# A change to a kernel

A Trainium2 kernel in raw Bass. Each change is traced through the code before it is run; then its result is given, and at the end why.

## The inputs

From the reference program:

~~~python
D_MODEL = 1024
BATCH = 1
SEQ = 2048
DEPTH = 2
DEC_BATCH = 1
DEC_SEQ = 64
PAST_LEN = 2048
F32 = jnp.float32
CHUNK = 64
Q_BLOCK = 128
EPS = 1e-6
N_EVEN = (DEPTH + 1) // 2
N_ODD = DEPTH // 2
H_A = 4
DK_A = 128
DV_A = 128
CONV_W = 4
H_B = 8
Q_LORA = 384
KV_LORA = 256
D_NOPE = 64
D_ROPE = 32
DV_B = 64
ROPE_THETA = 10000.0
H_C = 8
DK_C = 128
DV_C = 128
W_A = H_A * DV_A
W_B = H_B * DV_B
W_C = H_C * DV_C
QKV_A = H_A * (2 * DK_A + DV_A)
IN_E_SPLITS = (QKV_A, H_A, H_A, W_A, Q_LORA, KV_LORA + D_ROPE, W_B)
IN_E = QKV_A + 2 * H_A + W_A + Q_LORA + KV_LORA + D_ROPE + W_B
IN_O = 2 * H_C * DK_C + 2 * W_C
kernel_name = 'hybrid_streaming_gdn_mla_hgrn2_step'
_drawn_inputs = setup_inputs
def setup_inputs(seed: int = 0) -> dict:
    key = jax.random.key(seed)
    ks = jax.random.split(key, 32)
    D = D_MODEL
    def nrm(k, shape, s):
        return jax.random.normal(k, shape, F32) * s
    dt0 = jnp.exp(jax.random.uniform(ks[16], (N_EVEN, H_A), F32, math.log(1e-3), math.log(1e-1)))
    return {
        'x_prompt': nrm(ks[0], (BATCH, SEQ, D), 1.0),
        'x_sample': nrm(ks[1], (DEC_BATCH, DEC_SEQ, D), 1.0),
        'c_prompt': nrm(ks[2], (BATCH, D), 1.0),
        'c_sample': nrm(ks[3], (DEC_BATCH, D), 1.0),
        'cache_ckv': nrm(ks[4], (N_EVEN, DEC_BATCH, PAST_LEN, KV_LORA), 1.0),
        'cache_kr': nrm(ks[5], (N_EVEN, DEC_BATCH, PAST_LEN, D_ROPE), 1.0),
        'state_delta': nrm(ks[6], (N_EVEN, DEC_BATCH, H_A, DK_A, DV_A), 0.1),
        'state_conv': nrm(ks[7], (N_EVEN, DEC_BATCH, CONV_W - 1, QKV_A), 1.0),
        'state_hgrn': nrm(ks[8], (N_ODD, DEC_BATCH, H_C, DK_C, DV_C), 0.1),
        'w_ada': nrm(ks[9], (DEPTH, D, 3 * D), 0.5 * D ** -0.5),
        'b_ada': nrm(ks[10], (DEPTH, 3 * D), 0.01),
        'g_pre': 1.0 + nrm(ks[11], (DEPTH, D), 0.01),
        'g_post': 1.0 + nrm(ks[12], (DEPTH, D), 0.01),
        'w_in_e': nrm(ks[13], (N_EVEN, D, IN_E), D ** -0.5),
        'conv_w': nrm(ks[14], (N_EVEN, CONV_W, QKV_A), CONV_W ** -0.5),
        'a_log': jnp.log(jax.random.uniform(ks[15], (N_EVEN, H_A), F32, 1.0, 16.0)),
        'dt_bias': dt0 + jnp.log(-jnp.expm1(-dt0)),
        'g_norm_a': 1.0 + nrm(ks[17], (N_EVEN, DV_A), 0.01),
        'g_q': 1.0 + nrm(ks[18], (N_EVEN, Q_LORA), 0.01),
        'w_uq': nrm(ks[19], (N_EVEN, Q_LORA, H_B * (D_NOPE + D_ROPE)), Q_LORA ** -0.5),
        'g_kv': 1.0 + nrm(ks[20], (N_EVEN, KV_LORA), 0.01),
        'w_ukv': nrm(ks[21], (N_EVEN, KV_LORA, H_B * (D_NOPE + DV_B)), KV_LORA ** -0.5),
        'w_out_e': nrm(ks[22], (N_EVEN, W_A + W_B, D), (W_A + W_B) ** -0.5),
        'w_in_o': nrm(ks[23], (N_ODD, D, IN_O), D ** -0.5),
        'lb_logits': nrm(ks[24], (DEPTH, H_C * DK_C), 0.1),
        'g_norm_c': 1.0 + nrm(ks[25], (N_ODD, DV_C), 0.01),
        'w_out_o': nrm(ks[26], (N_ODD, W_C, D), W_C ** -0.5),
    }
def setup_inputs(seed=0):
    import zlib
    import numpy as np
    out = dict(_drawn_inputs(seed))
    spreads = {}
    factors = {'cache_ckv': 4.759,
     'cache_kr': 8.0,
     'state_hgrn': 33.696,
     'g_pre': 3.876,
     'g_post': 147.438,
     'g_norm_a': 200.0,
     'g_q': 48.417,
     'g_kv': 32.091,
     'g_norm_c': 200.0,
     'a_log': 2.97}
    for name, (base, spread) in spreads.items():
        noise = np.random.default_rng([zlib.crc32(name.encode()), seed]).standard_normal(out[name].shape)
        drawn = base * np.exp(spread * noise) if base else spread * noise
        out[name] = __import__('jax').numpy.asarray(drawn.astype(out[name].dtype))
    for name, factor in factors.items():
        out[name] = (out[name] * factor).astype(out[name].dtype)
    return out
~~~

## The kernel

This version passes the check below. Parts that the changes do not touch are left out, as marked.

~~~python
from contextlib import ExitStack
import concourse.bass as bass
from concourse import mybir
F32 = mybir.dt.float32
I32 = mybir.dt.int32
ALU = mybir.AluOpType
ACT = mybir.ActivationFunctionType
AX = mybir.AxisListType.X
P = 128
D = 1024
KD = D // P
SEQ = 2048
# ... lines 13 to 16 left out
CH = 64
# ... lines 18 to 22 left out
HB, NOPE, ROPE, DV = 8, 64, 32, 64
# ... lines 24 to 69 left out
def after_first(eng, body):
    body(0, 0, 0, first=True)
# ... lines 72 to 243 left out
def side_by_side(pe, left, right):
    for k in range(KD):
        first, last = (pe.matmul(dst, steps(k), weights(k), start=k == 0, stop=k == KD - 1) for dst, steps, weights in (left, right))
    return first, last
def norm_sems(sem, tag):
    S = {n: sem(f"{tag}_{n}") for n in ("x_ms", "x_rs", "xn", "xT", "hT_a", "hT_v")}
# ... lines 250 to 254 left out
    xt, xn, ms, rs, S = norm
# ... lines 256 to 260 left out
        xt, xn, ms, rs, S = norm
# ... lines 262 to 281 left out
        bank = [ps(f"a_p{i}") for i in range(6)]
# ... lines 283 to 491 left out
def since(eng, sem, n):
    if not (isinstance(n, int) and n <= 0):
        eng.wait_ge(sem, n)
def delta(nc, io, keep, scr, wk, ck, kr, pre_in):
    H = HA
    FIRST, LAST = (0, 1, 2), (3, 4)
    with ExitStack() as ctx:
# ... lines 499 to 506 left out
        lowT, low0, level0 = sb("d_lowT", [P, 5, CH]), sb("d_low0", [P, CH]), sb("d_level0", [P, CH])
# ... lines 508 to 511 left out
        vb, kb, kd, qe = (sb(f"d_{n}", [P, 4, H, P]) for n in ("vb", "kb", "kd", "qe"))
        A, MT = sb("d_A", [P, 4, H, CH]), sb("d_MT", [P, 4, H, CH])
        M, T0, U0, XI = sb("d_M", [P, H, CH]), sb("d_T0", [P, H, CH]), sb("d_U0", [P, H, CH]), sb("d_XI", [P, 5, H, CH])
        TU = sb("d_TU", [P, 2, 2, H, CH])
# ... lines 516 to 519 left out
        A0, A1, A2, BX, B1, B2, BS, BO = (ps(f"d_b{i}") for i in range(8))
        pe_names = "qkvT qkT kk MTt X1 X2 TU1 TU2 w wu wS kv o_ps oTt gates gcB0 lows"
        act_names = "ss qkn vb ex qkTc MTc K1 K2 wTc wuc osq oTc e8 ln expd gcTc"
        dve_names = "ssm kbd DE qe M A T0 U0 C1 C2 vn S osm og x8 u8 g tl batch init lowT gx diff sum8"
        R = {n: sem("d_" + n) for n in (pe_names + " " + act_names + " " + dve_names + " r8 or ident").split()}
# ... lines 525 to 533 left out
        def half(b, n):
            return b[:, n * H * CH:(n + 1) * H * CH].rearrange("p (h t) -> p h t", h=H)
# ... lines 536 to 538 left out
        valid = lambda t: 0 <= t < TILES
# ... lines 540 to 597 left out
        def _(pool):
            for n in range(5):
                pool.tensor_tensor(XI[:, n, :, :], over_heads(keep["ident"][:, 0:CH], H), over_heads(keep["ident"][:, CH:P], H), ALU.add)
            pool.tensor_tensor(low0[:, :], keep["low1"][:, 0:CH], keep["low1"][:, CH:P], ALU.add)
            pool.tensor_tensor(level0[:, :], keep["levels"][:, 0, 0:CH], keep["levels"][:, 0, CH:P], ALU.add)
            for b in (T0, U0):
# ... lines 604 to 611 left out
                    pool.wait_ge(R["osm"], t + 1)
                    pool.tensor_tensor(or4[:, :], os4[:, :], keep["mhalf"][:, 0:H], ALU.pow).then_inc(R["or"], 1)
        @block.scalar
        def _(act):
            def squares(a):
                act.wait_ge(R["qkvT"], a + 1)
                since(act, R["sum8"], a)
                for n, bank in enumerate((A0, A1)):
                    u_ = act.activation(flat(sqj[:, n * H:(n + 1) * H, :]), bank[:, :], ACT.Square)
                u_.then_inc(R["ss"], 1)
            def gates():
                act.wait_ge(const_in, 32)
                act.activation(nea[:, :], nea[:, :], ACT.Exp)
                act.wait_ge(R["x8"], 1)
                act.activation(e8[:, :, :], e8[:, :, :], ACT.Exp, scale=-1.0).then_inc(R["e8"], 1)
                act.wait_ge(R["u8"], 1)
                act.activation(l4[:, :, :], u8[:, :, H:8], ACT.Ln).then_inc(R["ln"], 1)
                squares(0)
                act.wait_ge(R["gates"], 1)
                act.copy(gcT[:, :], BS[0:TILES * H, 0:P]).then_inc(R["gcTc"], 1)
                act.wait_ge(R["tl"], 1)
                act.activation(bg[:, :, :], gc[:, :, :], ACT.Exp)
                act.activation(ek[:, :, :], tl[:, :, :], ACT.Exp).then_inc(R["expd"], 1)
            def values(a):
                for h in range(H):
                    v = act.activation(vb[:, a % 4, h, :], A2[:, h * P:(h + 1) * P], ACT.Copy, scale=beta[:, a, h:h + 1])
                v.then_inc(R["vb"], 1)
            def normed(a):
                act.wait_ge(R["r8"], a + 1)
                since(act, R["kbd"], a)
                for h in range(2 * H):
                    bank = (A0, A1)[h // H]
                    v = act.activation(qk[:, h, :], bank[:, h % H * P:(h % H + 1) * P], ACT.Copy, scale=r8[:, a % 2, h:h + 1])
                v.then_inc(R["qkn"], 1)
            def decays(a):
                act.wait_ge(R["DE"], a + 1)
                since(act, R["S"], 2 * (a - 3))
                act.activation(flat(EB[:, a % 4, :, :]), flat(gcB[:, a % 4, :, :]) if a else BO[:, :], ACT.Exp)
                act.activation(DE[:, 0:2, :, :], DE[:, 0:2, :, :], ACT.Exp).then_inc(R["ex"], 1)
            def qk_columns(a):
                act.wait_ge(R["qkT"], a + 1)
                since(act, R["kk"], a)
                since(act, R["qe"], a)
                act.copy(flat(qkT[:, 0:H, :]), A0[:, :])
                act.copy(flat(qkT[:, H:2 * H, :]), A1[:, :]).then_inc(R["qkTc"], 1)
            def M_columns(a):
                act.wait_ge(R["MTt"], a + 1)
                act.copy(MT[:, a % 4, :, :], half(A1, 0)).then_inc(R["MTc"], 1)
            def first(b, n):
                act.wait_ge(R["TU1"], 3 * b + n + 1)
                act.copy(TU[:, b % 2, :, :, :].rearrange("p a h t -> p (a h t)"), B1[:, :]).then_inc(R["K1"], 1)
            def second(c, n):
                act.wait_ge(R["TU2"], 2 * c + n - 2)
                if n == 3:
                    k_ = act.copy(TU[:, c % 2, :, :, :].rearrange("p a h t -> p (a h t)"), B2[:, :])
                else:
                    k_ = act.copy(TU[:, c % 2, 1, :, :], half(B2, 1))
                k_.then_inc(R["K2"], 1)
            def solved(c):
                act.wait_ge(R["w"], c + 1)
                for own, bank in zip(CHUNKS, (BX, B2)):
                    k_ = act.copy(wT[:, :, own], half(bank, 0))
                k_.then_inc(R["wTc"], 1)
                act.wait_ge(R["wu"], c + 1)
                since(act, R["vn"], 2 * c)
                act.copy(flat(u[:, :, :]), BO[:, :]).then_inc(R["wuc"], 1)
            def out_squares(t):
                act.wait_ge(R["o_ps"], t + 1)
                for h in range(H):
                    v = act.activation(oj[:, h, :], BO[:, h * P:(h + 1) * P], ACT.Square, scale=float(P) ** -0.5, accum_out=os4[:, h:h + 1])
                v.then_inc(R["osq"], 1)
            def out_columns(t):
                act.wait_ge(R["oTt"], t + 1)
                act.wait_ge(gn_in, 16)
                since(act, stored[t % 2], t // 2 * 16)
                by_chunk = lambda b: b.rearrange("p (h c t) -> p h c t", h=H, c=2)
                act.activation(by_chunk(flat(oT[:, t % 2, :, :])), by_chunk(BS[:, :])[:, :, ::-1, :], ACT.Copy, scale=gnT[:, 0:1]).then_inc(R["oTc"], 1)
            gates()
            act.wait_ge(R["batch"], 1)
            for t in STEPS:
# ... lines 692 to 722 stand in the diff
            def columns(a):
                pe.wait_ge(q_in[a % 4], (a // 4 + 1) * 16)
# ... lines 725 to 730 stand in the diff
            for n in range(5):
                mm = pe.transpose((BX, BO)[n // 4][:, n % 4 * P:(n % 4 + 1) * P], keep["levels"][:, n + 1, :], ident[:, :])
            mm.then_inc(R["lows"], 1)
            columns(0)
            pe.wait_ge(R["g"], 1)
            pe.matmul(B1[:, 0:TILES * H], cums[:, :], every(g[:, :, :]), start=True, stop=True)
            pe.matmul(B2[:, 0:TILES * H], blk[:, :], every(g[:, :, :]), start=True, stop=True)
            pe.matmul(BS[0:TILES * H, 0:P], every(g[:, :, :]), cums[:, :], start=True, stop=True).then_inc(R["gates"], 1)
            pe.wait_ge(R["lowT"], 1)
            pe.wait_ge(R["gx"], 1)
            for h in range(H):
                mm = pe.matmul(BO[:, h * P:(h + 1) * P], gx[:, h, :], cums[:, :], start=True, stop=True)
            mm.then_inc(R["gcB0"], 1)
            pe.wait_ge(R["init"], 1)
            pe.wait_ge(R["gcTc"], 1)
            pe.wait_ge(R["tl"], 1)
            def qk_columns(a):
                pe.wait_ge(R["qkn"], a + 1)
                for h in range(2 * H):
                    mm = pe.transpose((A0, A1)[h // H][:, h % H * P:(h % H + 1) * P], qk[:, h, :], ident[:, :])
                mm.then_inc(R["qkT"], 1)
            def products(a):
                pe.wait_ge(R["qkTc"], a + 1)
                pe.wait_ge(R["vb"], a + 1)
                for h in range(H):
                    for bank, right in ((A2, H + h), (A0, h)):
                        for own in CHUNKS:
                            mm = pe.matmul(half(bank, 0)[own, h, :], qkT[:, H + h, own], qkT[:, right, own], start=True, stop=True)
                mm.then_inc(R["kk"], 1)
            def M_columns(a):
                pe.wait_ge(R["M"], a + 1)
                for h in range(H):
                    for own in CHUNKS:
                        mm = pe.matmul(half(A1, 0)[own, h, :], M[own, h, :], ident[own, own], start=True, stop=True)
                mm.then_inc(R["MTt"], 1)
            def by_chunks(to, h, left, right):
                for own in CHUNKS:
                    mm = pe.matmul(to[own, h, :], left[own, h, :], right[own, h, :], start=True, stop=True)
                return mm
            def X_of(to, x, T_of, done):
                for h in range(H):
                    mm = by_chunks(to, h, MT[:, x % 4, :, :], T_of)
                mm.then_inc(done, 1)
            def TU_of(bank, n, U_of, done):
                for h in range(H):
                    if n < 4:
                        by_chunks(half(bank, 0), h, U_of, XI[:, n, :, :])
                    mm = by_chunks(half(bank, 1), h, XI[:, n, :, :], U_of)
                mm.then_inc(done, 1)
            def X_first(b, n):
                if n:
                    pe.wait_ge(R["K1"], 3 * b + n)
# ... lines 783 to 790 stand in the diff
                    pe.wait_ge(R["U0"], b + 1)
                    since(pe, R["K1"], 3 * b)
                TU_of(B1, n, TU[:, b % 2, 1, :, :] if n else U0[:, :, :], R["TU1"])
            def X_second(c, n):
                if n == 3:
                    pe.wait_ge(R["K1"], 3 * c + 3)
                else:
                    pe.wait_ge(R["K2"], 2 * c + 1)
                X_of(half(BX, 1), c, TU[:, c % 2, 0, :, :], R["X2"])
            def TU_second(c, n):
                pe.wait_ge(R["C2"], 2 * c + n - 2)
                TU_of(B2, n, TU[:, c % 2, 1, :, :], R["TU2"])
            def solve(c):
                pe.wait_ge(R["K2"], 2 * c + 2)
                pe.wait_ge(R["kbd"], c + 1)
                pe.wait_ge(R["vb"], c + 1)
                since(pe, R["og"], c)
                U = TU[:, c % 2, 1, :, :]
                for h in range(H):
                    for own, bank in zip(CHUNKS, (BX, B2)):
                        mm = pe.matmul(half(bank, 0)[:, h, :], kb[own, c % 4, h, :], U[own, h, :], start=True, stop=True)
                mm.then_inc(R["w"], 1)
                for h in range(H):
                    for own in CHUNKS:
                        mm = pe.matmul(heads(BO)[own, h, :], U[own, h, :], vb[own, c % 4, h, :], start=True, stop=True)
                mm.then_inc(R["wu"], 1)
            def chunk(t, c):
                lo, hi = c * CH, (c + 1) * CH
                if c:
                    pe.wait_ge(R["S"], 2 * t + 1)
                else:
                    pe.wait_ge(R["wuc"], t + 1)
                    pe.wait_ge(R["qe"], t + 1)
                    since(pe, R["oTc"], t)
                    if last(t):
                        pe.wait_ge(state_in, 16)
                    else:
                        since(pe, R["S"], 2 * t)
                for h in range(H):
                    mm = pe.matmul(BS[lo:hi, h * P:(h + 1) * P], wT[:, h, lo:hi], St[:, h, :], start=True, stop=True)
                    pe.matmul(heads(BO)[OTHERS[c], h, :], qe[:, t % 4, h, lo:hi], St[:, h, :], start=h == 0, stop=False, skip_group_check=True)
                mm.then_inc(R["wS"], 1)
            def into_state(t, c):
                lo, hi = c * CH, (c + 1) * CH
                pe.wait_ge(R["vn"], 2 * t + c + 1)
                if last(t) and c:
                    return
                for h in range(H):
                    mm = pe.matmul(BS[:, h * P:(h + 1) * P], kd[lo:hi, t % 4, h, :], vn[lo:hi, h, :], start=True, stop=True)
                mm.then_inc(R["kv"], 1)
            def within(t):
                pe.wait_ge(R["A"], t + 1)
                for h in range(H):
                    for own, other in zip(CHUNKS, OTHERS):
                        mm = pe.matmul(heads(BO)[other, h, :], A[own, t % 4, h, :], vn[own, h, :], start=False, stop=h == H - 1, skip_group_check=True)
                mm.then_inc(R["o_ps"], 1)
            def out_columns(t):
                pe.wait_ge(R["og"], t + 1)
                pe.wait_ge(R["S"], 2 * t + (1 if last(t) else 2))
                for h in range(H):
                    mm = pe.transpose(BS[:, h * P:(h + 1) * P], o[:, h, :], ident[:, :])
                mm.then_inc(R["oTt"], 1)
            for t in STEPS:
# ... lines 854 to 861 stand in the diff
                    TU_first(b, 0)
                if valid(c):
# ... lines 864 to 898 stand in the diff
                dve.wait_ge(R["ss"], a + 1)
                dve.tensor_reduce(ss8[:, a % 2, :], sqj[:, :, :], AX, ALU.add).then_inc(R["sum8"], 1)
                dve.wait_ge(R["sum8"], a + 1)
                dve.scalar_tensor_tensor(out=ss8[:, a % 2, :], in0=ss8[:, a % 2, :], scalar=EPS, in1=dk8[:, :], op0=ALU.add, op1=ALU.mult).then_inc(R["ssm"], 1)
            def exponents(a):
                rows = bc(gc[:, a, :], CH)
                if a:
                    dve.wait_ge(g_in[a % 4], (a // 4 + (1 if a % 4 else 0)) * 48)
                    dve.tensor_tensor(DE[:, 2, :, :], gcC[:, a % 4, :, :], rows, ALU.subtract).then_inc(R["diff"], 1)
                else:
                    dve.wait_ge(R["gcB0"], 1)
                    dve.wait_ge(R["tl"], 1)
                    for own in CHUNKS:
                        v = dve.tensor_tensor(DE[own, 2, :, :], heads(BO)[own, :, own], rows[own], ALU.subtract)
                    v.then_inc(R["diff"], 1)
                dve.wait_ge(R["diff"], a + 1)
                dve.scalar_tensor_tensor(out=DE[:, 0, :, :], in0=DE[:, 2, :, :], scalar=-1.0, in1=over_heads(masks[:, 0, :], H), op0=ALU.mult, op1=ALU.min)
                dve.tensor_tensor(DE[:, 1, :, :], DE[:, 2, :, :], over_heads(masks[:, 1, :], H), ALU.min).then_inc(R["DE"], 1)
            def gates():
                ln = Links(dve, link, 8, 0)
                for n, mask in enumerate((keep["strict"], keep["cums"])):
                    for own in CHUNKS:
                        dve.tensor_scalar(masks[own, n, :], mask[own, own], -1.0, 1.0e4, ALU.add, ALU.mult)
                dve.memset(dk8[:, 0:H], float(DK))
                dve.memset(dk8[:, H:8], 1.0)
                dve.memset(St[:, :, :], 0.0).then_inc(R["init"], 1)
                dve.wait_ge(R["lows"], 1)
                for own in CHUNKS:
                    dve.tensor_copy(lowT[own, 0:4, :], BX[own, :].rearrange("p (n t) -> p n t", t=P)[:, :, own])
                    v = dve.tensor_copy(lowT[own, 4, :], BO[own, own])
                v.then_inc(R["lowT"], 1)
                dve.wait_ge(R["init"], 1)
                dve.wait_ge(R["lowT"], 1)
                dve.wait_ge(ba_in, 16)
                dve.wait_ge(const_in, 32)
                dve.tensor_copy(e8[:, :, 0:H], ba[:, :, 0:H])
                ln.link(dve.tensor_tensor(xa[:, :, :], ba[:, :, H:8], over_tiles(dtb[:, :]), ALU.add))
                dve.scalar_tensor_tensor(out=e8[:, :, H:8], in0=xa[:, :, :], scalar=-1.0, in1=xa[:, :, :], op0=ALU.mult, op1=ALU.max).then_inc(R["x8"], 1)
                dve.wait_ge(R["e8"], 1)
                dve.tensor_scalar(u8[:, :, :], e8[:, :, :], 1.0, None, ALU.add).then_inc(R["u8"], 1)
                dve.wait_ge(R["u8"], 1)
                ln.link(dve.reciprocal(beta[:, :, :], u8[:, :, 0:H]))
                ln.link(dve.tensor_scalar(nbeta[:, :, :], beta[:, :, :], -1.0, None, ALU.mult))
                ln.link(dve.tensor_scalar(w4[:, :, :], u8[:, :, H:8], -1.0, None, ALU.add))
                ln.link(dve.tensor_tensor(w4[:, :, :], e8[:, :, H:8], w4[:, :, :], ALU.subtract))
                dve.wait_ge(R["ln"], 1)
                ln.link(dve.tensor_tensor(w4[:, :, :], w4[:, :, :], l4[:, :, :], ALU.add))
                ln.link(dve.scalar_tensor_tensor(out=w4[:, :, :], in0=xa[:, :, :], scalar=0.0, in1=w4[:, :, :], op0=ALU.max, op1=ALU.add))
                dve.scalar_tensor_tensor(out=g[:, :, :], in0=w4[:, :, :], scalar=-1.0, in1=over_tiles(nea[:, :]), op0=ALU.mult, op1=ALU.mult).then_inc(R["g"], 1)
                dve.wait_ge(R["g"], 1)
                dve.tensor_copy(gx[:, :, :], g[:, 0, :].unsqueeze(2).to_broadcast([P, H, P])).then_inc(R["gx"], 1)
                dve.wait_ge(R["gates"], 1)
                ln.link(dve.tensor_copy(every(gc[:, :, :]), B1[:, 0:TILES * H]))
                dve.tensor_tensor(every(tl[:, :, :]), B2[:, 0:TILES * H], every(gc[:, :, :]), ALU.subtract).then_inc(R["tl"], 1)
                roots(0)
                exponents(0)
                dve.wait_ge(R["ident"], 1)
                dve.wait_ge(R["expd"], 1)
                ln.end()
                dve.tensor_tensor(bg[:, :, :], beta[:, :, :], bg[:, :, :], ALU.mult).then_inc(R["batch"], 1)
            def keys_scaled(a):
                dve.wait_ge(R["qkn"], a + 1)
                since(dve, R["kv"], 2 * (a - 3))
                dve.tensor_tensor(kb[:, a % 4, :, :], qk[:, H:2 * H, :], bc(bg[:, a, :], P), ALU.mult)
                dve.tensor_tensor(kd[:, a % 4, :, :], qk[:, H:2 * H, :], bc(ek[:, a, :], P), ALU.mult).then_inc(R["kbd"], 1)
            def grown(a):
                dve.wait_ge(R["qkTc"], a + 1)
                dve.wait_ge(R["ex"], a + 1)
                since(dve, R["o_ps"], a - 3)
                dve.tensor_tensor(qe[:, a % 4, :, :], qkT[:, 0:H, :], EB[:, a % 4, :, :], ALU.mult).then_inc(R["qe"], 1)
            def into(dst, mask, src, at, done):
                dve.memset(hold[:, at:at + 1], 0.0)
                dve.copy_predicated(dst, mask.bitcast(I32).unsqueeze(1).to_broadcast([P, H, CH]), src).then_inc(done, 1)
            def inner(a):
                dve.wait_ge(R["kk"], a + 1)
                since(dve, R["MTt"], a)
                for h in range(H):
                    v = dve.scalar_tensor_tensor(out=M[:, h, :], in0=half(A2, 0)[:, h, :], scalar=nbeta[:, a, h:h + 1], in1=DE[:, 0, h, :], op0=ALU.mult, op1=ALU.mult)
                v.then_inc(R["M"], 1)
            def within(a):
                dve.tensor_tensor(A[:, a % 4, :, :], half(A0, 0), DE[:, 1, :, :], ALU.mult).then_inc(R["A"], 1)
            def pairs(a):
                dve.wait_ge(R["M"], a + 1)
                since(dve, R["TU1"], 3 * (a - 1) + 1)
                into(T0[:, :, :], low0[:, :], M[:, :, :], 5, R["T0"])
            def pairs_T(a):
                dve.wait_ge(R["MTc"], a + 1)
                into(U0[:, :, :], level0[:, :], MT[:, a % 4, :, :], 6, R["U0"])
# ... lines 987 to 993 stand in the diff
                into(XI[:, n, :, :], lowT[:, n, :], half(BX, 1), n, R["C2"])
            def new_values(t, c):
                lo, hi = c * CH, (c + 1) * CH
                dve.wait_ge(R["wS"], 2 * t + c + 1)
                since(dve, R["o_ps"], t)
                dve.tensor_tensor(flat(vn[lo:hi, :, :]), flat(u[lo:hi, :, :]), BS[lo:hi, :], ALU.subtract).then_inc(R["vn"], 1)
            def update(t, c):
                if last(t) and c:
                    return
                dve.wait_ge(R["kv"], 2 * t + c + 1)
                for h in range(H):
                    v = dve.scalar_tensor_tensor(out=St[:, h, :], in0=St[:, h, :], scalar=EB[:, t % 4, h, (c + 1) * CH - 1:(c + 1) * CH],
                                                 in1=BS[:, h * P:(h + 1) * P], op0=ALU.mult, op1=ALU.add)
                v.then_inc(R["S"], 1)
            def mean(t):
                dve.wait_ge(R["osq"], t + 1)
                dve.tensor_scalar(os4[:, :], os4[:, :], EPS, None, ALU.add).then_inc(R["osm"], 1)
            def gated(t):
                dve.wait_ge(R["or"], t + 1)
                dve.wait_ge(z_in[t % 2], (t // 2 + 1) * 32)
                since(dve, R["oTt"], t)
                for h in range(H):
                    v = dve.scalar_tensor_tensor(out=o[:, h, :], in0=BO[:, h * P:(h + 1) * P], scalar=or4[:, h:h + 1], in1=za[:, t % 2, h, :],
                                                 op0=ALU.mult, op1=ALU.mult)
                v.then_inc(R["og"], 1)
# ... lines 1019 to 1059 stand in the diff
    with ExitStack() as ctx:
        sb, ps, sem = stage(nc, ctx)
        wn, wv = sb(f"{tag}_wn", [P, 2, HB * NOPE]), sb(f"{tag}_wv", [P, 2, HB * DV])
        ck = sb(f"{tag}_ck", [P, 2, G, KL])
        kr = sb(f"{tag}_kr", [P, 2, G, HQ])
        cT = sb(f"{tag}_cT", [P, 2, 4 * P])
        bT = [ps(f"{tag}_t{i}") for i in range(3)]
        bK = [ps(f"{tag}_k{i}") for i in range(4)]
        w_in = sem(f"{tag}_w_in")
        in_ = [sem(f"{tag}_in0"), sem(f"{tag}_in1")]
        tr, tr_out, kr_out = sem(f"{tag}_tr"), sem(f"{tag}_tr_out"), sem(f"{tag}_kr_out")
        mmk, k_a, k_v, zeroed = sem(f"{tag}_mm"), sem(f"{tag}_k_a"), sem(f"{tag}_k_v"), sem(f"{tag}_zero")
        block = ctx.enter_context(nc.Block())
        ckd = io["p_ckv"][0, 0].rearrange("(g j p) c -> g p j c", p=P, j=G)
        krd = io["p_kr"][0, 0].rearrange("(g j p) c -> g p j c", p=P, j=G)
        @block.sync
        def _(sp):
            sp.wait_ge(zeroed, 1)
            for g in range(4):
                p = g % 2
                if g >= 2:
                    sp.wait_ge(tr, g - 1)
                sp.dma_start(ck[:, p, :, :], ckd[g]).then_inc(in_[p], 16)
                sp.dma_start(kr[:, p, :, NOPE:HQ], krd[g]).then_inc(in_[p], 16)
                if g == 0:
                    for k in range(2):
                        both = io["w_ukv"][0, k * P:(k + 1) * P, :].rearrange("p (h e c) -> e p h c", e=2, c=NOPE)
                        sp.dma_start(wn[:, k, :].rearrange("p (h c) -> p h c", c=NOPE), both[0]).then_inc(w_in, 16)
                        sp.dma_start(wv[:, k, :].rearrange("p (h c) -> p h c", c=DV), both[1]).then_inc(w_in, 16)
        N = 4
        PAIRS = HB // 2
        tiles, rows, width = G, P, G * P
        @block.gpsimd
        def _(pool):
            pool.wait_ge(tr, 2)
            for k in range(3):
                pool.dma_start(wu[:, k, :], io["w_uq"][0, k * P:(k + 1) * P, :]).then_inc(wu_in, 16)
        @block.tensor
        def _(pe):
            n = 0
            for g in range(N):
                p = g % 2
                pe.wait_ge(in_[p], (g // 2 + 1) * 32)
                if g:
                    pe.wait_ge(tr_out, g)
                    pe.wait_ge(kr_out, g)
                for j in range(tiles):
                    for k in range(2):
                        pe.transpose(bT[k][:, j * P:j * P + rows], ck[0:rows, p, j, k * P:(k + 1) * P], keep["ident"][0:rows, 0:rows])
                    mm = pe.transpose(bT[2][0:HQ, j * P:j * P + rows], kr[0:rows, p, j, :], keep["ident"][0:rows, 0:rows])
                mm.then_inc(tr, 1)
                pe.wait_ge(tr_out, g + 1)
                pe.wait_ge(w_in, 4 * 16)
                for m in range(PAIRS + tiles):
                    b = bK[n % 4]
                    if n >= 4:
                        if n % 2:
                            pe.wait_ge(k_v, (n - 4) // 2 + 1)
                        else:
                            pe.wait_ge(k_a, (n - 4) // 2 + 1)
                    for k in range(2):
                        if m < PAIRS:
                            mm = pe.matmul(b[:, 0:width], wn[:, k, m * P:(m + 1) * P], cT[:, k, 0:width], start=k == 0, stop=k == 1)
                        else:
                            j = m - PAIRS
                            mm = pe.matmul(b[0:rows, :], cT[:, k, j * P:j * P + rows], wv[:, k, :], start=k == 0, stop=k == 1)
                    mm.then_inc(mmk, 1)
                    n += 1
        def drain(eng, copy, odd, done):
            def f(g, n):
                for m in range(PAIRS + tiles):
                    if n % 2 == odd:
                        eng.wait_ge(mmk, n + 1)
                        b = bK[n % 4]
                        if m < PAIRS:
                            for e in range(2):
                                u = copy(kT[m // 2][0:NOPE, 2 * m % 4 + e, g * G * P:g * G * P + width], b[e * NOPE:(e + 1) * NOPE, 0:width])
                            u.then_inc(done, 1)
                        else:
                            copy(V[0:rows, g * G + m - PAIRS, :, :],
# ... lines 1140 to 1154 left out
        def _(dve):
            dve.memset(kr[:, :, :, 0:NOPE], 0.0).then_inc(zeroed, 1)
            f, n = drain(dve, dve.tensor_copy, 1, k_v), 0
            for g in range(N):
                dve.wait_ge(tr, g + 1)
                for half in kT:
                    u = dve.tensor_copy(half[NOPE:HQ, :, g * G * P:g * G * P + width],
# ... lines 1162 to 1164 left out
def attention(nc, io, keep, scr, kT, V, wu, wu_in, w_out, w_out_in):
# ... lines 1166 to 1168 left out
    with ExitStack() as ctx:
# ... lines 1170 to 1223 left out
        after = lambda z: sizes[z.m + 1] if z.m + 1 < len(sizes) else None
# ... lines 1225 to 1267 left out
        def _(pe):
# ... lines 1269 to 1326 left out
            def products(z, j, b):
                pe.wait_ge(pt_a, z.turned(j, b))
                pe.wait_ge(pt_b, z.turned(j, b))
                if b == 0 and z.p0 + j:
                    pe.wait_ge(oU_r, z.p0 + j)
                n = z.turned(j, b) % 2
                for i in range(4 * b, min(4 * b + 4, z.kt)):
                    rows = min(P, z.n - i * P)
                    for p in range(2):
                        mm = pe.matmul(ops[p * DV:(p + 1) * DV, 0:P], V[0:rows, i, 2 * j + p, :],
                                       PT[0:rows, n, p, i % 4 * P:(i % 4 + 1) * P], start=i == 0, stop=i == z.kt - 1)
                if b == z.ng - 1:
                    mm.then_inc(pv_r, 1)
            def pair(z, j):
# ... lines 1341 to 1351 left out
                for b in range(z.ng):
                    transposes(z, j, b, 0)
                    transposes(z, j, b, 1)
                    if b:
                        products(z, j, b - 1)
                    if b == z.mid and nz:
                        scores(nz, 2 * nj + 1)
                products(z, j, z.ng - 1)
# ... lines 1360 to 1501 left out
def sampled(nc, io, keep, scr, wk, ck, kr, pre_in):
    PAIRS, N = HB // 2, PAST + DEC
    GROUPS = [(g, 4, P) for g in range(4)] + [(4, 1, DEC)]
    with ExitStack() as ctx:
# ... lines 1506 to 1557 left out
        def _(pe):
# ... lines 1559 to 1645 left out
            def products(j, g):
                n = turn_no(j, g)
                pe.wait_ge((pt_a, pt_v)[n % 2], n // 2 + 1)
                if g == 0 and j:
                    pe.wait_ge(cx_r, j)
                _, blocks, rows = GROUPS[g]
                for i in range(blocks):
                    mm = pe.matmul(o[:, 0:KL], PT[0:rows, j % 2, 4 * g + i, :], ck[0:rows, 4 * g + i, :],
                                   start=g == 0 and i == 0, stop=g == 4)
                if g == 4:
                    mm.then_inc(pv_r, 1)
# ... lines 1657 to 1663 left out
            def values(j):
                pe.wait_ge(cxT_r, j + 1)
                for p in range(2):
                    for k in range(2):
                        at = (2 * j + p) * P + NOPE
                        mm = pe.matmul(t[1][p * DV:(p + 1) * DV, KL:KL + DEC], wk[:, k, at:at + DV],
                                       cxT[:, k, p * DEC:(p + 1) * DEC], start=k == 0, stop=k == 1)
                mm.then_inc(up_r, 1)
# ... lines 1672 to 1685 left out
            for j in range(PAIRS):
                for g in range(5):
# ... lines 1688 to 1692 left out
                    elif g:
                        products(j, g - 1)
                    if j and g == 1:
                        values(j - 1)
                for g in range(5) if j + 1 < PAIRS else (4,):
                    products(j, g)
            sum_columns(PAIRS - 1)
            values(PAIRS - 1)
# ... lines 1701 to 1831 left out
        bank = [ps(f"c_b{i}") for i in range(4)]
# ... lines 1833 to 1957 left out
        xt, xn, ms, rs, S = norm
# ... lines 1959 to 1966 left out
        bank = [ps(f"e_p{i}") for i in range(4)]
# ... lines 1968 to 2129 left out
def hgrn(nc, io, keep, scr):
    H = HC
    NL = len(LEVELS)
    with ExitStack() as ctx:
# ... lines 2134 to 2139 left out
        EG, ED = sb("h_EG", [P, H, P]), sb("h_ED", [P, 2, H])
# ... lines 2141 to 2150 left out
        bank = [ps(f"h_b{i}") for i in range(8)]
        names = "EG fin tail kdt kd_out dq dg qe kd2 l64 t64 o_ps sq os or og ogt oT_out mm y ms rs yn out turn turned".split()
        R = {n: sem("h_" + n) for n in names}
# ... lines 2154 to 2449 left out
        def _(dve):
# ... lines 2451 to 2494 left out
            def grown(u, p):
                dve.wait_ge(R["EG"], u + 1)
                since(dve, qSs, u - 1)
                dve.tensor_tensor(qe[:, p, :, :], rq[:, p, 0, :, :], EG[:, :, :], ALU.mult).then_inc(R["qe"], 1)
            def over_tile(u, p):
                dve.wait_ge(R["l64"], u + 1)
                first, whole = EG[:, :, CH - 1:CH], EG[:, :, P - 1:P]
                quarters = kdT[:, p, :, :].rearrange("p (j e) (c t) -> p j (e c) t", e=2, c=2)
                if last(u):
                    dve.tensor_copy(ED[:, p, :].unsqueeze(2), first)
                    dve.memset(quarters[:, :, 1:3, :], 0.0)
                else:
                    dve.tensor_tensor(ED[:, p, :].unsqueeze(2), first, whole, ALU.mult)
                    early = quarters[:, :, 0::3, :]
                    dve.tensor_tensor(early, early, whole.rearrange("p (j e) o -> p j e o", e=2).to_broadcast([P, H // 2, 2, CH]), ALU.mult)
                dve.tensor_tensor(qe[:, p, :, CH:P], qe[:, p, :, CH:P], first.to_broadcast([P, H, CH]), ALU.mult).then_inc(R["kd2"], 1)
# ... lines 2511 to 2559 left out
            def step(t, p, i):
# ... lines 2561 to 2567 left out
                if more:
                    differences(u, pu, 2)
                    queries(u, pu, 1)
                    grown(u, pu)
# ... lines 2572 to 2657 left out
def constants():
# ... lines 2659 to 2665 left out
    half = ROPE // 2
    inv = (np.float32(10000.0) ** (-np.arange(half, dtype=np.float32) / np.float32(half))).astype(np.float32)
# ... lines 2668 to 2692 left out
~~~

## The check

Each version is built for the chip and then run in the instruction-level simulator with its race detector on. The run must end, and the outputs must be finite and agree with the reference within bounds. A version can fail by a data race, a semaphore race, a deadlock, NaN or inf, wrong values, a read of memory that it has not written, or a refusal by the build. The simulator fills memory that was never written with NaN and refuses most reads of bytes that still belong to an earlier tile. The race detector takes semaphore waits and drains, with what follows from them, as order. Queue order serves between TensorE's matmuls and transposes, except in the row-tile case below; on another engine it does not order a compute instruction's write after an earlier compute instruction's read, whatever the distance. It also counts as data races, when nothing orders them, two engines on one PSUM bank and 32-partition quadrant, reads included; two matmuls from different row tiles of one tiling mode into one bank and quadrant; and two Pool instructions in which different Q7 cores both read or both write the same 16 partitions, the cores being counted from each operand's start partition. A wait on an engine's compute instruction covers its earlier compute instructions. Most reads of SBUF or PSUM bytes last written under another tensor's name are refused, padding included.

## Change 1, to the kernel above

~~~diff
--- before.py
+++ after.py
@@ -692,31 +692,32 @@
                 a, b, c = t + 3, t + 2, t + 1
                 if valid(a) and a:
                     squares(a)
+                if valid(a):
+                    values(a)
                 if valid(b):
                     first(b, 0)
-                if valid(a):
-                    values(a)
                 if valid(c):
                     second(c, 3)
                 if valid(a):
                     normed(a)
+                if valid(b):
+                    first(b, 1)
+                if valid(a):
                     decays(a)
                 if valid(t):
                     out_squares(t)
-                if valid(b):
-                    first(b, 1)
                 if valid(a):
                     qk_columns(a)
                 if valid(c):
                     second(c, 4)
-                if valid(t):
-                    out_columns(t)
-                if valid(a):
-                    M_columns(a)
                 if valid(b):
                     first(b, 2)
                 if valid(c):
                     solved(c)
+                if valid(a):
+                    M_columns(a)
+                if valid(t):
+                    out_columns(t)
         @block.tensor
         def _(pe):
             ident, cums, blk = keep["ident"], keep["cums"], keep["blk"]
@@ -725,6 +726,8 @@
                 since(pe, R["A"], a)
                 since(pe, R["MTc"], a)
                 for n, bank in enumerate((A0, A1, A2)):
+                    if n == 2:
+                        since(pe, R["C1"], 3 * (a - 1) + 1)
                     for h in range(H):
                         mm = pe.transpose(bank[:, h * P:(h + 1) * P], sc[:, a % 4, n * H + h, :], ident[:, :])
                 mm.then_inc(R["qkvT"], 1)
@@ -783,8 +786,7 @@
                 else:
                     pe.wait_ge(R["MTc"], b + 1)
                     pe.wait_ge(R["T0"], b + 1)
-                    since(pe, R["wTc"], b - 1)
-                X_of(half(BX, 0), b, TU[:, b % 2, 0, :, :] if n else T0[:, :, :], R["X1"])
+                X_of(half(BX if n else A2, 0), b, TU[:, b % 2, 0, :, :] if n else T0[:, :, :], R["X1"])
             def TU_first(b, n):
                 pe.wait_ge(R["C1"], 3 * b + n + 1)
                 if not n:
@@ -854,8 +856,6 @@
                 a, b, c = t + 3, t + 2, t + 1
                 if valid(a) and a:
                     columns(a)
-                if valid(b):
-                    X_first(b, 0)
                 if valid(t):
                     chunk(t, 0)
                 if valid(b):
@@ -864,35 +864,38 @@
                     X_second(c, 3)
                 if valid(t):
                     into_state(t, 0)
+                if valid(b):
+                    since(pe, R["wTc"], b - 1)
+                    X_first(b, 1)
                 if valid(c):
                     TU_second(c, 3)
                 if valid(t):
                     chunk(t, 1)
                 if valid(b):
-                    X_first(b, 1)
+                    TU_first(b, 1)
                 if valid(t):
                     into_state(t, 1)
                     within(t)
-                if valid(b):
-                    TU_first(b, 1)
-                if valid(a):
-                    qk_columns(a)
                 if valid(c):
                     X_second(c, 4)
                 if valid(a):
-                    products(a)
+                    qk_columns(a)
+                if valid(b):
+                    X_first(b, 2)
                 if valid(c):
                     TU_second(c, 4)
-                if valid(b):
-                    X_first(b, 2)
-                if valid(t):
-                    out_columns(t)
                 if valid(a):
-                    M_columns(a)
+                    products(a)
                 if valid(b):
                     TU_first(b, 2)
                 if valid(c):
                     solve(c)
+                if valid(a):
+                    M_columns(a)
+                if valid(t):
+                    out_columns(t)
+                if valid(a):
+                    X_first(a, 0)
         @block.vector
         def _(dve):
             def roots(a):
@@ -987,7 +990,7 @@
             def first(b, n):
                 dve.wait_ge(R["X1"], 3 * b + n + 1)
                 since(dve, R["TU1"], 3 * (b - 1) + n + 1)
-                into(XI[:, n, :, :], lowT[:, n, :], half(BX, 0), n, R["C1"])
+                into(XI[:, n, :, :], lowT[:, n, :], half(BX if n else A2, 0), n, R["C1"])
             def second(c, n):
                 dve.wait_ge(R["X2"], 2 * c + n - 2)
                 since(dve, R["TU2"], 2 * (c - 1) + n - 2)
@@ -1019,41 +1022,40 @@
             gates()
             for t in STEPS:
                 a, b, c = t + 3, t + 2, t + 1
-                if valid(b):
-                    pairs_T(b)
-                    first(b, 0)
                 if valid(a) and a:
                     roots(a)
                 if valid(t):
                     new_values(t, 0)
-                if valid(a) and a:
-                    exponents(a)
                 if valid(c):
                     second(c, 3)
                 if valid(t):
                     update(t, 0)
-                    new_values(t, 1)
                 if valid(b):
                     first(b, 1)
+                if valid(t):
+                    new_values(t, 1)
+                if valid(a) and a:
+                    exponents(a)
+                if valid(c):
+                    second(c, 4)
                 if valid(t):
                     update(t, 1)
                 if valid(a):
                     keys_scaled(a)
+                if valid(b):
+                    first(b, 2)
                 if valid(t):
                     mean(t)
-                if valid(c):
-                    second(c, 4)
+                if valid(a):
+                    grown(a)
                 if valid(t):
                     gated(t)
                 if valid(a):
-                    grown(a)
-                if valid(a):
                     inner(a)
-                if valid(b):
-                    first(b, 2)
-                if valid(a):
+                    pairs(a)
                     within(a)
-                    pairs(a)
+                    pairs_T(a)
+                    first(a, 0)
 def keys(nc, io, keep, scr, kT, V, wu, wu_in):
     G = 4
     tag = "kp"
~~~

### Trace

**1. Hunks.**
- ACT loop: order becomes squares(a), values(a), first(b,0), second(c,3), normed(a), first(b,1), decays(a), out_squares(t), qk_columns(a), second(c,4), first(b,2), solved(c), M_columns(a), out_columns(t).
- PE `columns`: new wait `C1 >= 3(a-1)+1` before the transposes into A2.
- PE `X_first`: n=0 writes half(A2,0), not BX. The `wTc` wait leaves n=0.
- PE loop: columns(a), chunk(t,0), TU_first(b,0), X_second(c,3), into_state(t,0), wTc wait, X_first(b,1), TU_second(c,3), chunk(t,1), TU_first(b,1), into_state(t,1), within, X_second(c,4), qk_columns(a), X_first(b,2), TU_second(c,4), products(a), TU_first(b,2), solve(c), M_columns(a), out_columns(t), X_first(a,0).
- DVE `first`: n=0 reads A2.
- DVE loop: roots, new_values(t,0), second(c,3), update(t,0), first(b,1), new_values(t,1), exponents(a), second(c,4), update(t,1), keys_scaled, first(b,2), mean, grown, gated, inner, pairs, within, pairs_T(a), first(a,0).

TILES, STEPS, the start of `roots` and the declarations of sqj and DE are left out.

**2. Counts.** X1 increments run X_first(0,0), (0,1), (0,2), (1,0), so the value 3b+n+1 still names the right one. C1 follows the same order. The new wait is skipped for a=0 (-2), needs 1 for a=1 (first(0,0)) and 4 for a=2 (first(1,0)). Both are issued at the end of the previous step.

**3. Bank A2.** Does anything meet on it?
- X_first(a,0) overwrites the `products` result that `inner(a)` reads. It waits `T0 >= a+1`, raised by pairs(a), which follows inner on DVE and waits `M`. Ordered.
- DVE first(a,0) waits X1. `columns(a+1)` waits C1 for it before writing A2.
- ACT values(a) reads A2 after squares(a), which waits qkvT. For a=0, squares(0) runs in gates. `products` waits `vb`.
- values(a+1) against DVE first(a,0): qkvT follows the C1 wait, which closes it.

**4. Bank BX, the question of two engines on it.** half(BX,0) and half(BX,1) are 256 fp32 columns each, so both lie in one bank. The Trainium skill, "PSUM — Partial Sum Buffer", states that disjoint columns of one bank and quadrant still collide. The PE accesses in one step are X_second(c,3), X_first(b,1), X_second(c,4), X_first(b,2) and solve(c). Each write must follow the DVE read before it.
- X_second(c,3) after ACT `solved(c-1)` read BX: chunk(t,0) precedes it and waits `wuc >= t+1`, with t = c-1, raised after wTc. For c=0 there is no earlier solved. After DVE first(b-1,2): TU_first(b-1,2) waited C1.
- X_first(b,1) after DVE second(c,3) reads half(BX,1): it now stands before TU_second(c,3), which holds the `C2` wait. PE's waits between X_second(c,3) and X_first(b,1) are into_state(t,0) `vn >= 2t+1`, `wTc >= b-1`, and `K1 >= 3b+1`.

**5. Testing those three waits.**
- `vn >= 2t+1` is new_values(t,0), which precedes second(c,3) on DVE. It does not cover the read.
- `wTc >= b-1` is solved(b-2) = solved(t) of the previous step, older than the read.
- `K1 >= 3b+1` is ACT first(b,0), which waits TU1 of TU_first(b,0). That was issued before X_second(c,3) and waited C1 of first(b,0) from the previous DVE step. ACT's earlier waits in the step (qkvT, sum8 >= a) are also older. ACT second(c,3) comes after first(b,0).

So nothing orders X_first(b,1) after DVE second(c,3). The other direction: second(c,3) waits `X2 >= 2c+1` and `since TU2 2(c-1)+1`. DVE's earlier waits in the step on other engines' work, `ss`, `wS >= 2t+1` and `o_ps >= t`, come from columns(a), chunk(t,0) and within(t-1). All of these PE points precede X_first(b,1), so the read is not ordered after that write either.

**6. Real numbers.** At t=-1, with c=0, b=1, a=2: PE issues columns(2), TU_first(1,0), X_second(0,3) (X2=1), `since wTc 0` (skipped), then X_first(1,1), which waits `K1 >= 4`. X_second(0,3) waited only `K1 >= 3`. DVE runs roots(2), then second(0,3), which waits X2 >= 1 and reads `half(BX, 1)` on all 128 partitions. PE writes `half(BX, 0)` on both 64-partition chunks once ACT has copied B1. The TensorE write and the VectorE read share bank BX and all quadrants with no order. Middle trips repeat this, as step 5 shows for valid t. On the last trips b is invalid and the pair disappears.

**7. How the passing order avoided it.** There TU_second(c,3), with `C2 >= 2c+1`, stood before X_first(b,1). TU_first(b,1), with its C1 wait, stood before X_second(c,4), and TU_second(c,4) before X_first(b,2). The change swaps the first and third pairs.

**8. The second pair.** X_second(c,4) still follows TU_first(b,1), whose `C1 >= 3b+2` covers DVE first(b,1). X_first(b,2) now precedes TU_second(c,4). Between them, qk_columns(a) waits `qkn`, from normed(a), which depends on r8, roots(a) and kbd >= a, all before second(c,4) on DVE. `K1 >= 3b+2` traces back to first(b,1) on DVE, also earlier. This is a second unordered pair of the same kind: X_first(b,2) against DVE second(c,4). Where a is valid it stands from t=-1. solve(c) follows TU_first(b,2) and TU_second(c,4), whose C1 and C2 waits cover both reads.

**9. Deadlock before t=-1?**
- t=-3 (a=0): ACT values, normed, decays, qk_columns, M_columns. PE qk_columns, products, M_columns (waits M), X_first(0,0) (waits MTc, T0). DVE keys_scaled, grown, inner, pairs, within, pairs_T (waits MTc), first(0,0) (waits X1). Each wait is met.
- t=-2: columns(1) needs A, MTc and C1 at 1, all present. TU_first(0,0) needs C1=1 and U0=1. DVE roots(1) needs ss from squares(1). DVE first(0,1) needs X_first(0,1), which needs K1=1 from ACT first(0,0), ahead of normed. ACT first(0,1) needs TU_first(0,1), which needs C1=2, given before exponents(1). decays(1) then gets DE. No cycle.
- Steady state: PE TU_second(c,3) waits C2 from second(c,3). chunk(t,1) waits S from update(t,0), which needs into_state(t,0), issued earlier. solve(c) waits `og >= c` from gated(t), which needs mean, the Pool power and out_squares, and those need within, issued earlier. ACT solved(c) precedes M_columns(a), matching PE's order. Every wait has an earlier producer.

**10. Remaining places.**
- XI slot 0: first(a,0) waits `TU1 >= 3(a-1)+1`, the last reader of that slot.
- T0: pairs(a) rewrites it after X_first(a-1,0), which DVE first(a-1,0) already waited for through X1.
- U0: pairs_T(a) follows pairs(a), whose TU1 wait covers TU_first(a-1,0).
- TU slot b%2: ACT first(b,0) follows solved(b-2), which waited `wu`, so solve's reads of U are done.
- DE: exponents(a) against within(a-1) on the same engine. first(b,1) waits X1, which chains through C1 of first(a-1,0), issued after within. Closed.

**11. Weighing.** The new A2 use is guarded by the T0 and C1 waits, and the printed waits form no cycle. The BX pairs of steps 6 and 8 lack order on every schedule, first at t=-1: X_first(1,1) writing BX against DVE second(0,3) reading it. The forecast is a data race, as a PSUM bank conflict on BX.

Verdict before the run: it fails with a data race (chance of passing: 5 in 100).

### Result

The version failed with a data race.

~~~text
PsumBankConflict: PSUM bank conflict (core 0): PE WRITE(d_b3) and the earlier DVE READ(d_b3) both use PSUM bank 3, partitions 0-31, and nothing orders them: the earlier instruction is DVE instruction #1236 and engine PE is only synchronized with DVE instructions through #1232.
Prior Instruction I-7411 : DVE CopyPredicated out=[dt.float32@d_XI_set+768:[[1280, 128], [1, 256]]] in=[dt.int32@d_lowT_set+192:[[320, 128], [0, 4], [1, 64]], dt.float32@d_b3_set+256:[[512, 128], [1, 256]]]  update:S[d_C2]++1
Current Instruction I-3387 :  PE Matmult wait:S[d_K1]>=4 out=[dt.float32@d_b3_set:[[512, 64], [1, 64]]] in=[dt.float32@d_TU_set+512:[[1024, 64], [1, 64]], dt.float32@d_MT_set+256:[[1024, 64], [1, 64]]] start_tensor_calc=True stop_tensor_calc=True tile_size=(64, 64) tile_position=(0, 0) 
~~~

## Trying a fix

Steps 5 and 6 found it: DVE #1236 is `second(0,3)` reading `d_b3` (BX) at +256; the PE matmul waiting `K1>=4` is `X_first(1,1)`, synchronized only through #1232. Both `X_first` calls need the matching C2 count; waiting there keeps the new order.

~~~diff
--- before.py
+++ after.py
@@ -784,4 +784,5 @@
                 if n:
                     pe.wait_ge(R["K1"], 3 * b + n)
+                    since(pe, R["C2"], 2 * (b - 1) + n)
                 else:
                     pe.wait_ge(R["MTc"], b + 1)
~~~

With c = b-1, the wait asks for 2c+1 at n=1 and 2c+2 at n=2, exactly after `second(c,3)` and `second(c,4)`; b=0 skips it. Both reads need only X2 increments already issued on PE, and their earlier DVE work needs no later `X_first`, so no cycle appears. The next C2 increments follow these waits. What remains is a hidden fault elsewhere in the reordering, such as in left-out lines. Chance of passing: 88 in 100.

The patched version passed the check.

The run confirms that the two C2 waits leave no reported race and no deadlock; the patched version was not run on a chip. It does not show that the n=2 wait alone was needed. The patch cures the fault and gives up the overlap of `X_first` with the BX reads. The forecast's "need only X2 increments" is false: `second` also has `since(dve, R["TU2"], 2 * (c - 1) + n - 2)`, likewise met by earlier PE work.

## Why change 1 failed

The Trainium skill, "PSUM — Partial Sum Buffer", gives the rule: two engines on one bank and quadrant collide even at disjoint columns. On a chip, an overlap in time raises `PSUM_COLLISION` (status 1004) and can give the reader wrong data, here bound for XI.

Before the change both accesses also used BX, but `TU_second(c, 3)` stood ahead of `X_first(b, 1)`, and its `C2` wait put the write after the read.

The trace in hindsight. Steps 4 to 6 decided it: step 4 set out the bank rule, step 5 tested each PE wait between `X_second(c,3)` and `X_first(b,1)`, and step 6 named the reported pair.

Steps 6 and 9 took the range of `STEPS` from the offsets, as its line is left out. Step 1 is wrong that the start of `roots` is left out: a hunk of the diff ends with `def roots(a):`, and the next printed line, `dve.wait_ge(R["ss"], a + 1)`, is its first. Steps 8 and 9 rest on the lines that raise `r8`, which are left out.

The message settles the first pair only; step 8's pair was not reported before the failing run stopped. The patched version keeps the changed loop order and ends in the simulator, which agrees with step 9.

To carry over. When steps are reordered and two engines use one PSUM bank and quadrant, even in different columns, check that waits or drains order each pair of their accesses, directly or through other engines. A wait inside a step that now stands after the write no longer protects it.
